# A change to a kernel

A Trainium2 kernel in Tile. Each change is traced through the code before it is run; then its result is given, and at the end why.

## The inputs

From the reference program:

~~~python
D_MODEL = 1024
BATCH = 1
SEQ = 512
DEPTH = 1
MEM_LEN = 256
MIX_WIDTH = D_MODEL
HGRN_WIDTH = MIX_WIDTH // 2
MLSTM_WIDTH = MIX_WIDTH - HGRN_WIDTH
HGRN_HEADS = 4
HGRN_HEAD_DIM = HGRN_WIDTH // HGRN_HEADS
MLSTM_HEADS = 4
MLSTM_HEAD_DIM = MLSTM_WIDTH // MLSTM_HEADS
CONV_WIDTH = 5
XATTN_HEADS = 4
XATTN_HEAD_DIM = D_MODEL // XATTN_HEADS
D_FF = 4 * D_MODEL
CHUNK = 64
NORM_EPS = 1e-6
MLSTM_FGATE_BIAS = 3.0
IN_SPLITS = (HGRN_WIDTH, HGRN_WIDTH, HGRN_WIDTH, HGRN_WIDTH, HGRN_WIDTH,
             MLSTM_WIDTH, MLSTM_WIDTH, MLSTM_WIDTH, MLSTM_WIDTH,
             MLSTM_HEADS, MLSTM_HEADS, MLSTM_HEADS, MLSTM_HEADS)
D_IN = 5 * HGRN_WIDTH + 4 * MLSTM_WIDTH + 4 * MLSTM_HEADS
kernel_name = "bidir_hgrn2_mlstm_hybrid_encoder"
_drawn_inputs = setup_inputs
def setup_inputs(seed: int = 0) -> dict:
    key = jax.random.key(seed)
    ks = jax.random.split(key, 20)
    def nrm(k, shape, scale):
        return jax.random.normal(k, shape, jnp.float32) * scale
    def gain(k, shape):
        return 1.0 + 0.05 * jax.random.normal(k, shape, jnp.float32)
    fgate_offset = jnp.concatenate([jnp.zeros((D_IN - 2 * MLSTM_HEADS,), jnp.float32),
                                    jnp.full((2 * MLSTM_HEADS,), MLSTM_FGATE_BIAS, jnp.float32)])
    return {
        "x": nrm(ks[0], (BATCH, SEQ, D_MODEL), 1.0),
        "mem": nrm(ks[1], (BATCH, MEM_LEN, D_MODEL), 1.0),
        "norm_mix": gain(ks[2], (DEPTH, D_MODEL)),
        "norm_xattn": gain(ks[3], (DEPTH, D_MODEL)),
        "norm_mem": gain(ks[4], (DEPTH, D_MODEL)),
        "norm_mlp": gain(ks[5], (DEPTH, D_MODEL)),
        "norm_final": gain(ks[6], (D_MODEL,)),
        "w_in": nrm(ks[7], (DEPTH, D_MODEL, D_IN), D_MODEL ** -0.5),
        "b_in": nrm(ks[8], (DEPTH, D_IN), 0.02) + fgate_offset,
        "hgrn_lb_logits": nrm(ks[9], (2, DEPTH, HGRN_WIDTH), 0.5),
        "hgrn_norm": gain(ks[10], (DEPTH, HGRN_WIDTH)),
        "mlstm_conv_w": nrm(ks[11], (DEPTH, CONV_WIDTH, 2 * MLSTM_WIDTH), CONV_WIDTH ** -0.5),
        "mlstm_conv_b": nrm(ks[12], (DEPTH, 2 * MLSTM_WIDTH), 0.02),
        "mlstm_norm": gain(ks[13], (DEPTH, MLSTM_WIDTH)),
        "w_out": nrm(ks[14], (DEPTH, MIX_WIDTH, D_MODEL), MIX_WIDTH ** -0.5),
        "w_xq": nrm(ks[15], (DEPTH, D_MODEL, D_MODEL), D_MODEL ** -0.5),
        "w_xkv": nrm(ks[16], (DEPTH, D_MODEL, 2 * D_MODEL), D_MODEL ** -0.5),
        "w_xo": nrm(ks[17], (DEPTH, D_MODEL, D_MODEL), D_MODEL ** -0.5),
        "w_up": nrm(ks[18], (DEPTH, D_MODEL, D_FF), D_MODEL ** -0.5),
        "w_down": nrm(ks[19], (DEPTH, D_FF, D_MODEL), D_FF ** -0.5),
    }
def setup_inputs(seed=0):
    import zlib
    import numpy as np
    out = dict(_drawn_inputs(seed))
    spreads = {}
    factors = {'norm_xattn': 8.0,
     'norm_mem': 8.0,
     'hgrn_norm': 2.713,
     'mlstm_conv_b': 8.0,
     'mlstm_norm': 3.136,
     'norm_mlp': 6.197}
    for name, (base, spread) in spreads.items():
        noise = np.random.default_rng([zlib.crc32(name.encode()), seed]).standard_normal(out[name].shape)
        drawn = base * np.exp(spread * noise) if base else spread * noise
        out[name] = __import__('jax').numpy.asarray(drawn.astype(out[name].dtype))
    for name, factor in factors.items():
        out[name] = (out[name] * factor).astype(out[name].dtype)
    return out
~~~

## The kernel

This version passes the check below.

~~~python
from contextlib import ExitStack
from itertools import chain
import numpy as np
import concourse.bass as bass
import concourse.tile as tile
from concourse import mybir
from concourse._compat import with_exitstack
F32 = mybir.dt.float32
F32R = mybir.dt.float32r
U8 = mybir.dt.uint8
AF = mybir.ActivationFunctionType
ALU = mybir.AluOpType
AX = mybir.AxisListType
PSUM = bass.MemoryType.PSUM
P = 128
S = 512
D = 1024
M = 256
KT = D // P
NT = S // P
NH = 4
EPS = 1e-6
NEG = -1.0e30
KSCALE = float(128 ** -0.5)
XSCALE = float(256 ** -0.5)
V_XATTN, V_MEM, V_MLP = 0, 8, 16
V_Q, V_FF, V_FB, V_G = 24, 28, 32, 36
V_MQK, V_MO, V_GATE = 40, 48, 52
V_HN, V_MN = 53, 57
V_CW, V_CB, V_LB = 61, 101, 109
NV = 117
C_ID, C_MF, C_MB, C_SEL, NC1 = 0, 128, 256, 384, 392
C_INC, C_SUF, C_ISUF, C_PRE, C_ONE = 0, 128, 256, 384, 512
NC_ = NC1 + 640
LEVELS = (1, 2, 4, 8, 16, 32, 64)
def _split_order():
    def d(m, c0, n):
        return [("d", m, 0, c0 + P * i) for i in range(n)]
    def t(m, k0, c0, n=4):
        return [("t", m, k0 + 2 * i, c0) for i in range(n)]
    seq = t("in", 0, 1536) + [("d", "gate", 0, 0)]
    for g in (0, 512, 1024, 2048):
        seq += d("in", g, 2)
    for g in (0, 512, 1024):
        seq += d("in", g + 256, 2)
    seq += d("in", 2560, 2) + d("in", 3072, 2) + d("in", 2304, 2)
    seq += t("in", 0, 3584) + d("in", 4096, 2) + d("in", 4352, 2)
    seq += d("in", 2816, 2) + d("in", 3328, 2)
    seq += d("kv", 0, 8) + t("kv", 0, 1024) + t("kv", 0, 1536)
    seq += t("out", 0, 0) + t("out", 0, 512)
    seq += d("xq", 0, 8)
    seq += t("xo", 0, 0) + t("xo", 0, 512)
    for f in range(4):
        for j in range(4):
            seq += d("up", 1024 * f + P * j, 1) + d("up", 1024 * f + P * (j + 4), 1)
        for g in range(2):
            seq += [("t", "down", 8 * f + 2 * g + k, c) for k in (0, 4) for c in (0, 512)]
    return seq
SEQ = _split_order()
SIDX = {key: i for i, key in enumerate(SEQ)}
@with_exitstack
def trunk(ctx: ExitStack, tc: tile.TileContext, x, mem, wpk, vec, cst, lmask, rmask, rows, out):
    nc = tc.nc
    big = ctx.enter_context(tc.tile_pool(name="big", bufs=1))
    sb = ctx.enter_context(tc.tile_pool(name="sb", bufs=1))
    psm = ctx.enter_context(tc.tile_pool(name="psm", bufs=4, space=PSUM))
    pss = ctx.enter_context(tc.tile_pool(name="pss", bufs=4, space=PSUM))
    v, sc, gp, pe = nc.vector, nc.scalar, nc.gpsimd, nc.tensor
    cnt = [0]
    def nm(s):
        cnt[0] += 1
        return f"{s}_{cnt[0]}"
    def T(tag, w, bufs, dt=F32):
        return (sb if w == 516 else big).tile([P, w], dt, tag=tag, name=nm(tag), bufs=bufs)
    def mmb():
        return psm.tile([P, 512], F32, tag="mm", name=nm("mm"))
    def smb():
        return pss.tile([P, 512], F32, tag="sm", name=nm("sm"))
    def tiny(w):
        return sb.tile([P, w], F32, tag=f"tiny{w}", name=nm("tiny"), bufs=2 if w == 8 else 6)
    def ap(t, off, *dims):
        a = t[:, :]
        return bass.AP(a.tensor, a.offset + off, [list(a.ap[0])] + [list(d) for d in dims])
    A16 = lambda: T("as", 2560, 2)
    A4 = lambda dt=F32: T("a4", 1024, 10, dt)
    T2 = lambda: T("t2", 516, 5)
    G4 = lambda dt=F32: T("gate", 1024, 2, dt)
    RG = lambda: T("rg", 1024, 1)
    VV = lambda: T("vv", 516, 8)
    XT = lambda: [T("xT", 4096, 2, F32R) for _ in range(2)]
    YT1 = lambda dt=F32R: T("yT", 1024, 8, dt)
    hl = lambda t: (t[:, 0:512], t[:, 512:1024])
    cs = sb.tile([P, NC1], F32, name="cs")
    vc = sb.tile([P, NV], F32, name="vc")
    lm = sb.tile([P, len(LEVELS) * P], U8, name="lm")
    ident = cs[:, C_ID:C_ID + P]
    grow1 = RG()
    xin = [A16(), A16()]
    xtile = [xin[t // 2][:, (t % 2) * 1024:(t % 2) * 1024 + 1024] for t in range(4)]
    misc = sb.tile([P, 64], F32, name="misc")
    nh = misc[:, 0:1]
    nh0 = misc[:, 1:2]
    gp.memset(nh0, -0.5)
    sc.activation(nh, nh0, AF.Copy)
    def load_x(t):
        nc.sync.dma_start(out=xtile[t], in_=x[t * P:t * P + P, :])
    load_x(0)
    nc.scalar.dma_start(out=grow1[0:1, :], in_=rows[0:1, :])
    nc.scalar.dma_start(out=cs, in_=cst[:, 0:NC1])
    one1 = misc[0:1, 63:64]
    gp.memset(one1, 1.0)
    gmix = [mmb(), mmb()]
    for g in range(2):
        pe.matmul(gmix[g], lhsT=one1.to_broadcast([1, P]), rhs=grow1[0:1, g * 512:g * 512 + 512], start=True, stop=True)
    def small_setup():
        lmf = A4()
        nc.sync.dma_start(out=vc, in_=vec)
        nc.sync.dma_start(out=lmf[:, 0:len(LEVELS) * P], in_=lmask)
        v.tensor_copy(lm, lmf[:, 0:len(LEVELS) * P])
        le, lr = tiny(8), tiny(8)
        lg = vc[:, V_LB:V_LB + 8]
        v.tensor_tensor(out=le, in0=lg, in1=lg, op=ALU.subtract)
        sc.activation(le, le, AF.Exp)
        v.reciprocal(lr, le)
        v.tensor_tensor(out=le, in0=le, in1=lr, op=ALU.mult)
        v.tensor_tensor(out=lb[:, 0:8], in0=le, in1=le, op=ALU.subtract)
        v.tensor_scalar(out=lb[:, 8:16], in0=lb[:, 0:8], scalar1=-1.0, scalar2=1.0, op0=ALU.mult, op1=ALU.add)
        v.tensor_copy(selr, cs[:, C_SEL:C_SEL + 8])
        v.tensor_scalar(out=negb, in0=vc[:, V_FF:V_FF + 8], scalar1=-1.0, scalar2=None, op0=ALU.mult)
    selr = sb.tile([P, 8], F32R, name="selr")
    lb = misc[:, 10:26]
    negb = misc[:, 2:10]
    def rstd_of(ss, w, n):
        ms = tiny(w)
        v.tensor_scalar(out=ms, in0=ss, scalar1=1.0 / n, scalar2=EPS, op0=ALU.mult, op1=ALU.add)
        r = tiny(w)
        gp.tensor_tensor(out=r, in0=ms, in1=nh.to_broadcast([P, w]), op=ALU.pow)
        return r, ms
    chains = []
    turn = [0]
    rate = [1]
    def tick():
        for _ in range(rate[0]):
            tick1()
    def tick1():
        if chains:
            turn[0] += 1
            g = chains[turn[0] % min(2, len(chains))]
            try:
                next(g)
            except StopIteration:
                chains.remove(g)
    def drain():
        while chains:
            tick()
    st_tiles, hl_tiles = {}, {}
    def load(i):
        if i >= len(SEQ) or i in st_tiles or SEQ[i][1] == "down":
            return
        t = T("st", 1024, 3)
        nc.sync.dma_start(out=t, in_=wpk[i])
        st_tiles[i] = t
    def split(i):
        if i >= len(SEQ) or i in hl_tiles or SEQ[i][1] == "down":
            return
        load(i)
        s = st_tiles[i]
        hi, lo = T("wh", 1024, 3, F32R), T("wl", 1024, 3, F32R)
        split_out(hi, lo, s)
        hl_tiles[i] = (hi, lo)
    def weights(key):
        i = SIDX[key]
        with (tc.high_priority() if i > 2 else ExitStack()):
            for n in range(i, i + 3):
                split(n)
            load(i + 3)
        return hl_tiles[i]
    def split_out(dst_hi, dst_lo, src):
        sc.activation(dst_hi, src, AF.Copy)
        v.tensor_tensor(out=dst_lo, in0=src, in1=dst_hi.bitcast(F32), op=ALU.subtract)
    def mm3(ps, ah, al, bh, bl, first, last):
        pe.matmul(ps, lhsT=ah, rhs=bh, start=first, stop=False)
        pe.matmul(ps, lhsT=ah, rhs=bl, start=False, stop=False)
        pe.matmul(ps, lhsT=al, rhs=bh, start=False, stop=last)
    def xk(tiles, n=512):
        o = []
        for k in range(8):
            t = tiles[k // 4]
            b = (k % 4) * 2 * n
            o.append((t[:, b:b + n], t[:, b + n:b + 2 * n]))
        return o
    def proj_d(mat, c0, xs, n=512, count=2):
        for j in range(count):
            wh, wl = weights(("d", mat, 0, c0 + P * j))
            ps = mmb()
            for k in range(8):
                z = slice(k * P, k * P + P)
                mm3(ps[:, :n], wh[:, z], wl[:, z], xs[k][0], xs[k][1], k == 0, k == 7)
                if k == 3:
                    tick()
            yield ps
            tick()
    def proj_t(mat, k0, c0, xs, ntile=4, pre=None, late=False):
        acc = [mmb() for _ in range(ntile)]
        def part(t, q, w):
            for k in range(2):
                kk = 2 * q + k
                xh, xl = xs[kk][0][:, t * P:t * P + P], xs[kk][1][:, t * P:t * P + P]
                z = slice(k * 512, k * 512 + 512)
                mm3(acc[t], xh, xl, w[0][:, z], w[1][:, z], kk == 0, kk == 7)
        for q in range(2 if late else 3):
            w = weights(("t", mat, k0 + 2 * q, c0))
            for t in range(ntile):
                part(t, q, w)
                if t % 2 == 1:
                    tick()
        if pre is not None:
            pre()
        tail = [(q, weights(("t", mat, k0 + 2 * q, c0))) for q in range(2 if late else 3, 4)]
        for t in range(ntile):
            for q, w in tail:
                part(t, q, w)
            yield t, acc[t]
            if t % 2 == 1:
                tick()
    xT = XT()
    load(0)
    load_x(1)
    load_x(2)
    load(1)
    load_x(3)
    junk = G4()
    for t in range(4):
        xt = xtile[t]
        ss = tiny(1)
        sc.activation(junk, xt, AF.Square, accum_out=ss)
        r, _ = rstd_of(ss, 1, D)
        with tc.high_priority():
            for g in range(2):
                xg = xt[:, g * 512:g * 512 + 512]
                v.scalar_tensor_tensor(out=xg, in0=xg, scalar=r, in1=gmix[g], op0=ALU.mult, op1=ALU.mult)
                ps = smb()
                for k in range(4):
                    pe.transpose(ps[:, k * P:k * P + P], xg[:, k * P:k * P + P], ident)
                p3 = ps[:, :].rearrange("p (k t) -> p k t", t=P)
                split_out(ap(xT[g], t * P, [1024, 4], [1, P]), ap(xT[g], 512 + t * P, [1024, 4], [1, P]), p3)
        if t < 2:
            split(t)
    small_setup()
    xs = xk(xT)
    vh = []
    def bias_row(i):
        b = T2()
        nc.sync.dma_start(out=b[:, 0:512], in_=rows[1 + i // 2:2 + i // 2, (i % 2) * 512:(i % 2) * 512 + 512].to_broadcast([P, 512]))
        return b
    bvh = bias_row(0)
    for t, ps in proj_t("in", 0, 1536, xs):
        d = VV()
        v.tensor_tensor(out=d[:, 0:512], in0=ps, in1=bvh[:, 0:512], op=ALU.add)
        vh.append(d)
    ys = [None] * 8
    def hgrn_evac(p, which, psums, st):
        for j, ps in psums:
            h = 2 * p + j
            if which == 0:
                sg = T2()
                bq = vc[:, V_Q + h:V_Q + h + 1]
                sc.activation(sg[:, 0:512], ps, AF.Sigmoid, bias=bq)
                qt = T2()
                v.scalar_tensor_tensor(out=qt[:, 0:512], in0=ps, scalar=bq, in1=sg[:, 0:512], op0=ALU.add, op1=ALU.mult)
                st[h] = {"q": qt}
            else:
                dr = which - 1
                s_ = st[h]
                if dr == 0:
                    s_["f"], s_["k"] = A4(), A4()
                z = slice(dr * 512, dr * 512 + 512)
                c = dr * 4 + h
                sg = s_["f"][:, z]
                sc.activation(sg, ps, AF.Sigmoid, bias=vc[:, V_FF + c:V_FF + c + 1])
                kk = s_["k"][:, z]
                sc.activation(kk, ps, AF.Sigmoid, bias=negb[:, c:c + 1], scale=-1.0)
                oml, lbc = lb[:, 8 + c:9 + c], lb[:, c:c + 1]
                v.tensor_scalar(out=sg, in0=sg, scalar1=oml, scalar2=lbc, op0=ALU.mult, op1=ALU.add)
                v.tensor_scalar(out=kk, in0=kk, scalar1=oml, scalar2=None, op0=ALU.mult)
    def hgrn_chain(h, s_):
        q, f, k = s_["q"], s_["f"], s_["k"]
        q2 = A4()
        v.tensor_tensor(out=q2[:, 0:512], in0=q[:, 0:512], in1=f[:, 512:1024], op=ALU.mult)
        v.tensor_tensor(out=q2[:, 512:1024], in0=q[:, 0:512], in1=f[:, 0:512], op=ALU.mult)
        A = A16()
        Adiag = ap(A, 0, [512 + P, 4], [1, P])
        kc = T2()
        v.tensor_tensor(out=kc[:, 0:512], in0=k[:, 0:512], in1=k[:, 512:1024], op=ALU.add)
        yield
        ps = smb()
        for w in range(4):
            z = slice(w * P, w * P + P)
            pe.matmul(ps[:, z], lhsT=kc[:, z], rhs=q[:, z], start=True, stop=True)
        sc.activation(Adiag, ps[:, :].rearrange("p (w t) -> p w t", t=P), AF.Copy)
        def kcomb(L):
            t = T2()
            sc.activation(t[:, 0:512].rearrange("p (b e j) -> p b e j", e=2, j=L),
                          ap(k, 0, [2 * L, 512 // (2 * L)], [512 + L, 2], [1, L]), AF.Copy)
            return t
        kc = kcomb(1)
        yield
        for li, L in enumerate(LEVELS):
            ps = smb()
            for w in range(4):
                z = slice(w * P, w * P + P)
                pe.matmul(ps[:, z], lhsT=kc[:, z],
                          rhs=ap(q2, w * P, [2 * L, P // (2 * L)], [512 + L, 2], [1, L]), start=True, stop=True)
            update(q2, k, f, L)
            if L < 64:
                kc = kcomb(2 * L)
            v.copy_predicated(Adiag, lm[:, li * P:li * P + P].unsqueeze(1).to_broadcast([P, 4, P]),
                              ps[:, :].rearrange("p (w t) -> p w t", t=P))
            yield
        ps = smb()
        for b in range(2):
            w0, w1 = slice(b * 256, b * 256 + P), slice(b * 256 + P, b * 256 + 256)
            pe.matmul(ps[:, b * 256 + P:b * 256 + 256], lhsT=k[:, w0], rhs=q2[:, 512 + b * 256 + P:512 + b * 256 + 256], start=True, stop=True)
            pe.matmul(ps[:, b * 256:b * 256 + P], lhsT=k[:, 512 + b * 256 + P:512 + b * 256 + 256], rhs=q2[:, w0], start=True, stop=True)
        sc.activation(ap(A, P, [1024 + 256, 2], [1, P]), ap(ps, P, [256, 2], [1, P]), AF.Copy)
        sc.activation(ap(A, 512, [1024 + 256, 2], [1, P]), ap(ps, 0, [256, 2], [1, P]), AF.Copy)
        update(q2, k, f, 128)
        yield
        for dr in range(2):
            ps = smb()
            for i in range(2):
                if dr == 0:
                    pe.matmul(ps[:, i * 256:i * 256 + 256], lhsT=k[:, i * P:i * P + P], rhs=q2[:, 768:1024], start=True, stop=True)
                else:
                    pe.matmul(ps[:, i * 256:i * 256 + 256], lhsT=k[:, 768 + i * P:768 + i * P + P], rhs=q2[:, 0:256], start=True, stop=True)
            dst = ap(A, 256, [512, 2], [1, 256]) if dr == 0 else ap(A, 1024, [512, 2], [1, 256])
            sc.activation(dst, ps[:, :].rearrange("p (i t) -> p i t", t=256), AF.Copy)
        yield
        ps = smb()
        for t in range(4):
            for s in range(4):
                pe.matmul(ps[:, t * P:t * P + P], lhsT=A[:, s * 512 + t * P:s * 512 + t * P + P],
                          rhs=vh[s][:, h * P:h * P + P], start=(s == 0), stop=(s == 3))
        o = T2()
        sc.activation(o[:, 0:512], ps, AF.Copy)
        yield
        yield from head_out(o, s_["gate"], V_HN + h, h)
    def update(q2, k, f, L):
        nb = 512 // (2 * L)
        if L == 128:
            qa, ta = ap(q2, 0, [896, 2], [1, P]), ap(f, 640, [-384, 2], [0, P])
            v.tensor_tensor(out=qa, in0=qa, in1=ta, op=ALU.mult)
            ka, tb = ap(k, 0, [896, 2], [1, P]), ap(f, 128, [640, 2], [0, P])
            v.tensor_tensor(out=ka, in0=ka, in1=tb, op=ALU.mult)
            return
        qa = ap(q2, 0, [512 + L, 2], [2 * L, nb], [1, L])
        ta = ap(f, 512 + L, [-(512 + L), 2], [2 * L, nb], [0, L])
        v.tensor_tensor(out=qa, in0=qa, in1=ta, op=ALU.mult)
        ka = ap(k, 0, [512 + L, 2], [2 * L, nb], [1, L])
        tb = ap(f, L, [512 - L, 2], [2 * L, nb], [0, L])
        v.tensor_tensor(out=ka, in0=ka, in1=tb, op=ALU.mult)
        if L < 128:
            fa = ap(f, 0, [512, 2], [2 * L, nb])
            fb = ap(f, L, [512, 2], [2 * L, nb])
            v.tensor_tensor(out=fa, in0=fa, in1=fb, op=ALU.mult)
    def head_out(o, gate, gcol, idx):
        junk = T2()
        ss = tiny(4)
        for t in range(4):
            z = slice(t * P, t * P + P)
            sc.activation(junk[:, z], o[:, z], AF.Square, accum_out=ss[:, t:t + 1])
        r, _ = rstd_of(ss, 4, P)
        v.tensor_tensor(out=o[:, 0:512].rearrange("p (t e) -> p t e", e=P),
                        in0=o[:, 0:512].rearrange("p (t e) -> p t e", e=P),
                        in1=r.unsqueeze(2).to_broadcast([P, 4, P]), op=ALU.mult)
        yield
        ps = smb()
        for t in range(4):
            z = slice(t * P, t * P + P)
            pe.transpose(ps[:, z], o[:, z], ident)
        v.scalar_tensor_tensor(out=gate, in0=ps, scalar=vc[:, gcol:gcol + 1], in1=gate, op0=ALU.mult, op1=ALU.mult)
        ys[idx] = hl(YT1())
        split_out(ys[idx][0], ys[idx][1], gate)
        yield
    ml = {}
    def gates_proj():
        gh, gl = weights(("d", "gate", 0, 0))
        ps = mmb()
        for k in range(8):
            z = slice(k * P, k * P + P)
            mm3(ps, gh[:, z], gl[:, z], xs[k][0], xs[k][1], k == 0, k == 7)
        grow = A4()
        sc.activation(grow[:, 0:512], ps, AF.Identity, bias=vc[:, V_GATE:V_GATE + 1])
        ml["grow"] = grow
    def gates_chain():
        grow = ml["grow"]
        ps = smb()
        for t in range(4):
            pe.transpose(ps[:, t * P:t * P + P], grow[:, t * P:t * P + P], ident)
        gt = sb.tile([P, 64], F32, name="gt")
        v.tensor_copy(gt[:, :].rearrange("p (w g h) -> p w g h", g=4, h=4), ap(ps, 0, [P, 4], [32, 4], [1, 4]))
        ig = ap(gt, 0, [16, 4], [1, 8])
        z = ap(gt, 8, [16, 4], [1, 8])
        w3 = lambda t: t[:, :].rearrange("p (w c) -> p w c", c=8)
        az, u, s, s2, pl = tiny(32), tiny(32), tiny(32), tiny(32), tiny(32)
        v.scalar_tensor_tensor(out=w3(az), in0=z, scalar=-1.0, in1=z, op0=ALU.mult, op1=ALU.min)
        sc.activation(u, az, AF.Exp)
        v.tensor_scalar(out=s, in0=u, scalar1=2.0, scalar2=None, op0=ALU.add)
        v.reciprocal(s, s)
        v.tensor_tensor(out=s, in0=s, in1=u, op=ALU.mult)
        v.tensor_tensor(out=s2, in0=s, in1=s, op=ALU.mult)
        v.tensor_scalar(out=pl, in0=s2, scalar1=1.0 / 17, scalar2=1.0 / 15, op0=ALU.mult, op1=ALU.add)
        for n in (13, 11, 9, 7, 5, 3, 1):
            v.tensor_tensor(out=pl, in0=pl, in1=s2, op=ALU.mult)
            v.tensor_scalar(out=pl, in0=pl, scalar1=1.0 / n, scalar2=None, op0=ALU.add)
        v.scalar_tensor_tensor(out=pl, in0=pl, scalar=-2.0, in1=s, op0=ALU.mult, op1=ALU.mult)
        lf = tiny(32)
        v.scalar_tensor_tensor(out=w3(lf), in0=z, scalar=0.0, in1=w3(pl), op0=ALU.min, op1=ALU.add)
        for _ in range(4):
            yield
        tri = A4()
        nc.sync.dma_start(out=tri[:, 0:640], in_=cst[:, NC1:NC_])
        pb = smb()
        for i, c in enumerate((C_INC, C_SUF, C_ISUF, C_PRE, C_ONE)):
            pe.matmul(pb[:, i * 32:i * 32 + 32], lhsT=tri[:, c:c + P], rhs=lf, start=True, stop=True)
        bd = sb.tile([P, 128], F32, name="bd")
        b4 = lambda g, w, dr: bd[:, g * 32 + w * 8 + dr * 4:g * 32 + w * 8 + dr * 4 + 4]
        bg = lambda g, dr: ap(bd, g * 32 + dr * 4, [8, 4], [1, 4])
        pg = lambda i, dr: ap(pb, i * 32 + dr * 4, [8, 4], [1, 4])
        igd = lambda dr: ap(gt, dr * 4, [16, 4], [1, 4])
        for dr in range(2):
            v.tensor_tensor(out=bg(0, dr), in0=igd(dr), in1=pg(2 * dr, dr), op=ALU.subtract)
            v.tensor_tensor(out=bg(1, dr), in0=igd(dr), in1=pg(2 * dr + 1, dr), op=ALU.add)
        tot = lambda w, dr: pb[:, 128 + w * 8 + dr * 4:128 + w * 8 + dr * 4 + 4]
        gp.memset(bd[:, 64:128], 0.0)
        for w in (0, 1):
            v.tensor_tensor(out=b4(2, w, 0), in0=b4(1, w, 0), in1=tot(w + 1, 0), op=ALU.add)
            v.tensor_tensor(out=b4(2, 3 - w, 1), in0=b4(1, 3 - w, 1), in1=tot(2 - w, 1), op=ALU.add)
        v.tensor_tensor(out=b4(3, 0, 0), in0=b4(2, 0, 0), in1=tot(2, 0), op=ALU.add)
        v.tensor_tensor(out=b4(3, 3, 1), in0=b4(2, 3, 1), in1=tot(1, 1), op=ALU.add)
        ml["bd"] = lambda g, w, dr, h: bd[:, g * 32 + w * 8 + dr * 4 + h:g * 32 + w * 8 + dr * 4 + h + 1]
        yield
        lp = A4()
        gp.memset(lp[:, 0:512], 0.0)
        for dr in range(2):
            v.tensor_copy(ap(lp, dr * 32, [P, 4], [1, 4]), ap(lf, dr * 4, [8, 4], [1, 4]))
        ps = smb()
        for t in range(4):
            pe.transpose(ps[:, t * P:t * P + P], lp[:, t * P:t * P + P], ident)
        lrow = grow[:, 512:1024]
        sc.activation(lrow[0:64, 0:512], ps[0:64, :], AF.Copy)
        rm = lp[:, 512:1024]
        nc.sync.dma_start(out=rm[0:64, 0:512], in_=rmask)
        yield
        fm = A4()
        Fr, mr = fm[:, 0:512], fm[:, 512:1024]
        gp.memset(Fr[0:64, 0:512], 0.0)
        gp.memset(mr[0:64, 0:512], 0.0)
        def rows_ap(t, dr):
            a = t[0:4, 0:512] if dr == 0 else t[32:36, 0:512]
            if dr == 0:
                return a
            return bass.AP(a.tensor, a.offset + 511, [list(a.ap[0]), [-1, 512]])
        for dr in range(2):
            v.tensor_tensor_scan(out=rows_ap(mr, dr), data0=rows_ap(lrow, dr), data1=rows_ap(grow, dr),
                                 initial=0.0, op0=ALU.add, op1=ALU.max)
            v.tensor_tensor_scan(out=rows_ap(Fr, dr), data0=rows_ap(rm, dr), data1=rows_ap(lrow, dr),
                                 initial=0.0, op0=ALU.mult, op1=ALU.add)
        yield
        v.tensor_tensor(out=Fr[0:64, 0:512], in0=Fr[0:64, 0:512], in1=mr[0:64, 0:512], op=ALU.subtract)
        ar = big.tile([64, 1024], F32R, name="ar")
        split_out(ar[:, 0:512], ar[:, 512:1024], Fr[0:64, 0:512])
        ml["ar"] = ar
        ps = smb()
        for t in range(4):
            pe.transpose(ps[:, t * 64:t * 64 + 64], mr[0:64, t * P:t * P + P], ident[0:64, 0:64])
        em = sb.tile([P, 32], F32, name="em")
        sc.activation(em[:, :].rearrange("p (w g h) -> p w g h", g=2, h=4), ap(ps, 0, [64, 4], [32, 2], [1, 4]), AF.Exp, scale=-1.0)
        ml["em"] = em
        yield
    mv = []
    def mv_proj():
        b = bias_row(1)
        for t, ps in proj_t("in", 0, 3584, xs):
            d = VV()
            gp.memset(ap(d, P, [129, 4], [1, 1]), 1.0)
            v.tensor_tensor(out=ap(d, 0, [129, 4], [1, P]), in0=ps[:, :].rearrange("p (h e) -> p h e", e=P),
                            in1=b[:, 0:512].rearrange("p (h e) -> p h e", e=P), op=ALU.add)
            mv.append(d)
    mq = {}
    def conv_evac(h, isk, ps):
        c = (4 if isk else 0) + h
        pad = T2()
        gp.memset(pad[:, 0:2], 0.0)
        gp.memset(pad[:, 514:516], 0.0)
        sc.activation(pad[:, 2:514], ps, AF.Identity, bias=vc[:, V_MQK + c:V_MQK + c + 1])
        acc = T2()
        a = acc[:, 0:512]
        cw = lambda j: vc[:, V_CW + j * 8 + c:V_CW + j * 8 + c + 1]
        v.tensor_scalar(out=a, in0=pad[:, 0:512], scalar1=cw(0), scalar2=vc[:, V_CB + c:V_CB + c + 1], op0=ALU.mult, op1=ALU.add)
        for j in range(1, 5):
            v.scalar_tensor_tensor(out=a, in0=pad[:, j:j + 512], scalar=cw(j), in1=a, op0=ALU.mult, op1=ALU.add)
        sg = pad[:, 0:512]
        sc.activation(sg, a, AF.Sigmoid)
        if not isk:
            mq[h] = YT1(F32)
        v.scalar_tensor_tensor(out=mq[h][:, isk * 512:isk * 512 + 512], in0=a, scalar=KSCALE if isk else 1.0,
                               in1=sg, op0=ALU.mult, op1=ALU.mult)
    def mlstm_chain(h, gate):
        q, k = mq[h][:, 0:512], mq[h][:, 512:1024]
        St = A16()
        bcol, ar, em = ml["bd"], ml["ar"], ml["em"]
        for dr in range(2):
            pa = smb()
            lw = selr[0:64, dr * 4 + h:dr * 4 + h + 1].to_broadcast([64, P])
            pe.matmul(pa, lhsT=lw, rhs=ar[:, 0:512], start=True, stop=False)
            pe.matmul(pa, lhsT=lw, rhs=ar[:, 512:1024], start=False, stop=True)
            am = T2()
            cm = cs[:, C_MF + dr * P:C_MF + dr * P + P]
            v.tensor_tensor(out=am[:, 0:512].rearrange("p (w t) -> p w t", t=P), in0=pa[:, :].rearrange("p (w t) -> p w t", t=P),
                            in1=cm.unsqueeze(1).to_broadcast([P, 4, P]), op=ALU.add)
            for ws in range(4):
                for wt in (range(ws, 4) if dr == 0 else range(0, ws + 1)):
                    gap = abs(wt - ws)
                    col = ws * 640 + ((wt - ws) * P if dr == 0 else (4 - ws) * P + wt * P)
                    src = (am if gap == 0 else pa)[:, wt * P:wt * P + P]
                    sc.activation(St[:, col:col + P], src, AF.Exp, bias=bcol(gap, ws, dr, h))
            yield
        for ws in range(4):
            ps = smb()
            pe.matmul(ps, lhsT=k[:, ws * P:ws * P + P], rhs=q, start=True, stop=True)
            nf = 512 - ws * P
            a = St[:, ws * 640:ws * 640 + nf]
            v.tensor_tensor(out=a, in0=a, in1=ps[:, ws * P:512], op=ALU.mult)
            a = St[:, ws * 640 + nf:ws * 640 + 640]
            v.tensor_tensor(out=a, in0=a, in1=ps[:, 0:(ws + 1) * P], op=ALU.mult)
            if ws % 2 == 1:
                yield
        ho = T2()
        for wt in range(4):
            ps = smb()
            for dr in range(2):
                wss = list(range(0, wt + 1)) if dr == 0 else list(range(wt, 4))
                for i, ws in enumerate(wss):
                    col = ws * 640 + ((wt - ws) * P if dr == 0 else (4 - ws) * P + wt * P)
                    pe.matmul(ps[:, dr * 129:dr * 129 + 129], lhsT=St[:, col:col + P], rhs=mv[ws][:, h * 129:h * 129 + 129],
                              start=(i == 0), stop=(i == len(wss) - 1))
            den = ap(ps, P, [129, 2], [1, 1])
            e2 = ap(em, wt * 8 + h, [4, 2], [1, 1])
            nd = tiny(2)
            n3 = nd[:, :].unsqueeze(2)
            v.tensor_scalar(out=n3, in0=den, scalar1=-1.0, scalar2=None, op0=ALU.mult)
            v.tensor_tensor(out=n3, in0=n3, in1=den, op=ALU.max)
            v.tensor_tensor(out=n3, in0=n3, in1=e2, op=ALU.max)
            rd = tiny(2)
            v.reciprocal(rd, nd)
            z = slice(wt * P, wt * P + P)
            sc.activation(ho[:, z], ps[:, 0:P], AF.Copy, scale=rd[:, 0:1])
            v.scalar_tensor_tensor(out=ho[:, z], in0=ps[:, 129:257], scalar=rd[:, 1:2], in1=ho[:, z], op0=ALU.mult, op1=ALU.add)
            if wt % 2 == 1:
                yield
        yield from head_out(ho, gate, V_MN + h, 4 + h)
    hst = {}
    def hgrn_proj(p):
        for which, g in enumerate((0, 512, 1024)):
            for j, ps in enumerate(proj_d("in", g + 256 * p, xs)):
                hgrn_evac(p, which, [(j, ps)], hst)
    def gate_proj(c0, bcol, silu, buf=G4):
        gt = buf()
        for j, ps in enumerate(proj_d("in", c0, xs)):
            g = gt[:, j * 512:j * 512 + 512]
            b = vc[:, bcol + j:bcol + j + 1]
            sc.activation(g, ps, AF.Sigmoid, bias=b)
            if silu:
                v.scalar_tensor_tensor(out=g, in0=ps, scalar=b, in1=g, op0=ALU.add, op1=ALU.mult)
        return gt
    def qk_proj(p):
        for isk in range(2):
            for j, ps in enumerate(proj_d("in", 2560 + 512 * isk + 256 * p, xs)):
                conv_evac(2 * p + j, isk, ps)
                yield
    def hgrn_gate(p):
        gt = gate_proj(2048 + 256 * p, V_G + 2 * p, True)
        for j in range(2):
            hst[2 * p + j]["gate"] = gt[:, j * 512:j * 512 + 512]
    def hgrn_start(p):
        for j in range(2):
            chains.append(hgrn_chain(2 * p + j, hst[2 * p + j]))
    def mlstm_start(p, gt):
        for j in range(2):
            chains.append(mlstm_chain(2 * p + j, gt[:, j * 512:j * 512 + 512]))
    gates_proj()
    chains.append(gates_chain())
    hgrn_proj(0)
    drain()
    hgrn_start(0)
    hgrn_gate(0)
    hgrn_proj(1)
    list(qk_proj(0))
    hgrn_gate(1)
    drain()
    hgrn_start(1)
    for _ in range(4):
        tick()
    rate[0] = 2
    mv_proj()
    rate[0] = 1
    mo0 = gate_proj(4096, V_MO, False, RG)
    mo1 = gate_proj(4352, V_MO + 2, False)
    mt = [A4(), A4()]
    for t in range(2):
        a = mt[t]
        nc.sync.dma_start(out=a, in_=mem[t * P:t * P + P, :])
        s2_ = tiny(2)
        for c in range(2):
            jk = smb()
            sc.activation(jk, a[:, c * 512:c * 512 + 512], AF.Square, accum_out=s2_[:, c:c + 1])
        ss = tiny(1)
        v.tensor_tensor(out=ss, in0=s2_[:, 0:1], in1=s2_[:, 1:2], op=ALU.add)
        r, _ = rstd_of(ss, 1, D)
        v.tensor_scalar(out=a, in0=a, scalar1=r, scalar2=None, op0=ALU.mult)
    drain()
    mlstm_start(0, mo0)
    memT = [A4(F32R) for _ in range(4)]
    ms = [(memT[k // 2][:, (k % 2) * 512:(k % 2) * 512 + 256], memT[k // 2][:, (k % 2) * 512 + 256:(k % 2) * 512 + 512])
          for k in range(8)]
    for k in range(8):
        ps = smb()
        for t in range(2):
            pe.transpose(ps[:, t * P:t * P + P], mt[t][:, k * P:k * P + P], ident)
        g = vc[:, V_MEM + k:V_MEM + k + 1]
        hi, lo = ms[k]
        sc.activation(hi, ps[:, 0:256], AF.Copy, scale=g)
        v.scalar_tensor_tensor(out=lo, in0=ps[:, 0:256], scalar=g, in1=hi.bitcast(F32), op0=ALU.mult, op1=ALU.subtract)
    list(qk_proj(1))
    mlstm_start(1, mo1)
    kT = [A4(F32R) for _ in range(4)]
    for i in range(4):
        for j, ps in enumerate(proj_d("kv", 256 * i, ms, 256)):
            split_out(kT[i][:, j * 512:j * 512 + 256], kT[i][:, j * 512 + 256:j * 512 + 512], ps[:, :256])
    mvx = {}
    for c in range(2):
        for t, ps in proj_t("kv", 0, 1024 + 512 * c, ms, 2):
            d = A4(F32R)
            split_out(d[:, 0:512], d[:, 512:1024], ps)
            mvx[t, c] = d
    drain()
    xr = {}
    for c in range(2):
        for t in range(4):
            xr[t, c] = VV()[:, 0:512]
            nc.sync.dma_start(out=xr[t, c], in_=x[t * P:t * P + P, c * 512:c * 512 + 512])
    def stats(ssum, t, c):
        junk = T2()
        sc.activation(junk[:, 0:512], xr[t, c], AF.Square, accum_out=ssum[:, 2 * t + c:2 * t + c + 1])
    def proj_res(mat, k0, src, tgt, st, pre=None):
        for c in range(2):
            for t, ps in proj_t(mat, k0, 512 * c, src, pre=pre if c == 0 else None):
                v.tensor_tensor(out=xr[t, c], in0=ps, in1=xr[t, c], op=ALU.add)
                stats(st, t, c)
                transp(tgt, t, c)
    def transp(tgt, t, c):
        dst, gcol = tgt
        ps = smb()
        for k in range(4):
            pe.transpose(ps[:, k * P:k * P + P], xr[t, c][:, k * P:k * P + P], ident)
        for k in range(4):
            g = vc[:, gcol + 4 * c + k:gcol + 4 * c + k + 1]
            hi = dst[c][:, k * 1024 + t * P:k * 1024 + t * P + P]
            lo = dst[c][:, k * 1024 + 512 + t * P:k * 1024 + 512 + t * P + P]
            sc.activation(hi, ps[:, k * P:k * P + P], AF.Copy, scale=g)
            v.scalar_tensor_tensor(out=lo, in0=ps[:, k * P:k * P + P], scalar=g, in1=hi.bitcast(F32), op0=ALU.mult, op1=ALU.subtract)
    def rstd_tok(st, n=1.0):
        s4 = tiny(4)
        v.tensor_tensor(out=s4[:, :].unsqueeze(2), in0=ap(st, 0, [2, 4], [1, 1]), in1=ap(st, 1, [2, 4], [1, 1]), op=ALU.add)
        ms_ = tiny(4)
        v.tensor_scalar(out=ms_, in0=s4, scalar1=1.0 / D, scalar2=EPS, op0=ALU.mult, op1=ALU.add)
        return ms_
    st1 = misc[:, 26:34]
    x2T = XT()
    proj_res("out", 0, ys, (x2T, V_XATTN), st1)
    x2 = xk(x2T)
    ms1 = rstd_tok(st1)
    esc = misc[:, 50:58]
    gp.tensor_tensor(out=esc[:, 0:4], in0=ms1, in1=nh.to_broadcast([P, 4]), op=ALU.pow)
    v.tensor_scalar(out=esc[:, 0:4], in0=esc[:, 0:4], scalar1=XSCALE, scalar2=None, op0=ALU.mult)
    v.tensor_scalar(out=esc[:, 4:8], in0=esc[:, 0:4], scalar1=-1.0, scalar2=None, op0=ALU.mult)
    os_ = [None] * 8
    qd = {}
    def xattn_chain(h):
        sp = [smb(), smb()]
        for t in range(4):
            ps = sp[t // 2][:, (t % 2) * 256:(t % 2) * 256 + 256]
            for j in range(2):
                qh, ql = qd[h][j][:, t * P:t * P + P], qd[h][j][:, 512 + t * P:512 + t * P + P]
                kh, kl = kT[h][:, j * 512:j * 512 + 256], kT[h][:, j * 512 + 256:j * 512 + 512]
                mm3(ps, qh, ql, kh, kl, j == 0, j == 1)
        mx, sm, rs = tiny(4), tiny(4), tiny(4)
        prs = []
        for u in range(2):
            v.tensor_reduce(out=mx[:, 2 * u:2 * u + 2], in_=sp[u][:, :].rearrange("p (t k) -> p t k", k=256), op=ALU.max, axis=AX.X)
            v.tensor_tensor(out=mx[:, 2 * u:2 * u + 2], in0=mx[:, 2 * u:2 * u + 2], in1=esc[:, 4 + 2 * u:6 + 2 * u], op=ALU.mult)
            pr = T2()
            for i in range(2):
                t = 2 * u + i
                sc.activation(pr[:, i * 256:i * 256 + 256], sp[u][:, i * 256:i * 256 + 256], AF.Exp, bias=mx[:, t:t + 1],
                              scale=esc[:, t:t + 1], accum_out=sm[:, t:t + 1])
            v.reciprocal(rs[:, 2 * u:2 * u + 2], sm[:, 2 * u:2 * u + 2])
            for i in range(2):
                z = pr[:, i * 256:i * 256 + 256]
                v.tensor_scalar(out=z, in0=z, scalar1=rs[:, 2 * u + i:2 * u + i + 1], scalar2=None, op0=ALU.mult)
            prs.append(pr)
        yield
        pp = [smb(), smb()]
        for t in range(4):
            for j in range(2):
                c = (t % 2) * 256 + j * P
                pe.transpose(pp[j][:, t * P:t * P + P], prs[t // 2][:, c:c + P], ident)
        pT = T("as", 2560, 2, F32R)
        for j in range(2):
            split_out(pT[:, j * 1024:j * 1024 + 512], pT[:, j * 1024 + 512:j * 1024 + 1024], pp[j])
        yield
        for j in range(2):
            ps = mmb() if h < 2 else smb()
            for kt in range(2):
                vt = mvx[kt, h // 2]
                e0 = (h % 2) * 256 + j * P
                mm3(ps, vt[:, e0:e0 + P], vt[:, 512 + e0:512 + e0 + P], pT[:, kt * 1024:kt * 1024 + 512],
                    pT[:, kt * 1024 + 512:kt * 1024 + 1024], kt == 0, kt == 1)
            d = YT1()
            split_out(d[:, 0:512], d[:, 512:1024], ps)
            os_[2 * h + j] = hl(d)
    for h in range(4):
        qd[h] = []
        for ps in proj_d("xq", 256 * h, x2):
            d = YT1()
            split_out(d[:, 0:512], d[:, 512:1024], ps)
            qd[h].append(d)
        chains.append(xattn_chain(h))
    st2 = misc[:, 34:42]
    x3T = XT()
    proj_res("xo", 0, os_, (x3T, V_MLP), st2, drain)
    x3 = xk(x3T)
    ms2 = rstd_tok(st2)
    r4 = tiny(4)
    gp.tensor_tensor(out=r4, in0=ms2, in1=nh.to_broadcast([P, 4]), op=ALU.pow)
    rrow = RG()
    def rms_row():
        ps = smb()
        for t in range(4):
            pe.transpose(ps[:, t * P:t * P + P], r4[:, t:t + 1].to_broadcast([P, P]), ident)
        sc.activation(rrow[:, 0:512], ps, AF.Copy)
    ORDER = ("P1", "P2", "P6", "P5", "P7", "P3", "P4")
    JOBS = [("P1", 0), ("P2", 0), ("P1", 1), ("P2", 1)] + [(p, g) for p in ORDER[2:] for g in range(2)]
    raw, jobs_hl = {}, {}
    def raw_load(f, n):
        if n == 0 or n == 2:
            t = A16()
            raw[f, n], raw[f, n + 1] = t[:, 0:1024], t[:, 1024:2048]
        elif n >= 4:
            raw[f, n] = (G4() if n < 6 else A4())[:, :]
        g, kc = divmod(n, 4)
        i = SIDX["t", "down", 8 * f + 2 * g + 4 * (kc // 2), 512 * (kc % 2)]
        nc.sync.dma_start(out=raw[f, n], in_=wpk[i])
    def source(f, p, g):
        b11, b12, b21, b22 = [raw[f, 4 * g + n] for n in range(4)]
        sub = lambda o, a, b: v.tensor_tensor(out=o, in0=a, in1=b, op=ALU.subtract)
        if p == "P1":
            return b11
        if p == "P2":
            return b21
        if p == "P3":
            return b22
        if p == "P5":
            sub(b11, b22, raw[f, g, "T2"])
            return b11
        if p == "P6":
            return raw[f, g, "T2"]
        if p == "P7":
            return b12
        sub(b21, b21, raw[f, g, "T2"])
        return b21
    def early_sums(f, g):
        b11, b12, b21, b22 = [raw[f, 4 * g + n] for n in range(4)]
        v.tensor_tensor(out=b12, in0=b22, in1=b12, op=ALU.subtract)
        t2 = raw[f, g, "T2"] = A4()[:, :]
        v.tensor_tensor(out=t2, in0=b12, in1=b11, op=ALU.add)
    def job(f, n):
        if n >= len(JOBS):
            if f < 3:
                split(SIDX["d", "up", 0, 1024 * (f + 1)] + n - len(JOBS))
            return None
        if (f, n) not in jobs_hl:
            s_ = source(f, *JOBS[n])
            hi, lo = T("wh", 1024, 3, F32R), T("wl", 1024, 3, F32R)
            split_out(hi, lo, s_)
            jobs_hl[f, n] = (hi, lo)
        return jobs_hl[f, n]
    def finish(t, r, first):
        o = 1 - first
        sc.activation(xr[t, first], xr[t, first], AF.Copy, scale=r)
        (nc.scalar if t == 3 else nc.sync).dma_start(out=out[t * P:t * P + P, first * 512:first * 512 + 512], in_=xr[t, first])
        z = xr[t, o]
        v.scalar_tensor_tensor(out=z, in0=z, scalar=r, in1=gfin[:, o * 512:o * 512 + 512], op0=ALU.mult, op1=ALU.mult)
        nc.sync.dma_start(out=out[t * P:t * P + P, o * 512:o * 512 + 512], in_=z)
    st3 = misc[:, 42:50]
    pieces = {}
    def add_to(t, c, ps, fin=False):
        z = xr[t, c]
        v.tensor_tensor(out=z, in0=ps, in1=z, op=ALU.add)
        if not fin:
            return
        stats(st3, t, c)
        if t not in pieces:
            pieces[t] = c
            v.tensor_tensor(out=z, in0=z, in1=gfin[:, c * 512:c * 512 + 512], op=ALU.mult)
            return
        s1 = tiny(1)
        v.tensor_tensor(out=s1, in0=st3[:, 2 * t:2 * t + 1], in1=st3[:, 2 * t + 1:2 * t + 2], op=ALU.add)
        r, _ = rstd_of(s1, 1, D)
        finish(t, r, pieces[t])
    for f in range(4):
        sta = []
        for p in range(4):
            a = []
            for j in range(2):
                ps, = proj_d("up", 1024 * f + P * (p + 4 * j), x3, count=1)
                for n in ((0, 1), (2, 3), (4,), (5,), (6,), (7,), (), ())[2 * p + j]:
                    raw_load(f, n)
                if p == 3 and j == 1:
                    with tc.high_priority():
                        job(f, 0)
                        job(f, 1)
                if f == 0 and p == 0 and j == 0:
                    rms_row()
                y = T2()[:, 0:512]
                v.scalar_tensor_tensor(out=y, in0=ps, scalar=0.0, in1=rrow[:, 0:512], op0=ALU.max, op1=ALU.mult)
                sc.activation(y, y, AF.Square)
                a.append(y)
            if p % 2 == 0:
                a11 = A4(F32R)
            o = (p % 2) * 512
            e = {}
            h, l = a11[:, o:o + 256], a11[:, o + 256:o + 512]
            split_out(h, l, a[0][:, 0:256])
            e["P1"] = (h, l)
            kb = A4(F32R)
            split_out(kb[:, 0:512], kb[:, 512:1024], a[1])
            e["P2"], e["P4"] = [(kb[:, u:u + 256], kb[:, 512 + u:768 + u]) for u in (0, 256)]
            sa, sb_ = T2()[:, 0:512], T2()[:, 0:512]
            s1, s2, s3, s4 = sa[:, 0:256], sa[:, 256:512], sb_[:, 0:256], sb_[:, 256:512]
            x1, x2_, x3_, x4 = a[0][:, 0:256], a[0][:, 256:512], a[1][:, 0:256], a[1][:, 256:512]
            v.tensor_tensor(out=s1, in0=x2_, in1=x4, op=ALU.add)
            v.tensor_tensor(out=s2, in0=s1, in1=x1, op=ALU.subtract)
            v.tensor_tensor(out=s3, in0=x1, in1=x2_, op=ALU.subtract)
            v.tensor_tensor(out=s4, in0=x3_, in1=s2, op=ALU.subtract)
            ya, yb = YT1(), YT1()
            split_out(ya[:, 0:512], ya[:, 512:1024], sa)
            split_out(yb[:, 0:512], yb[:, 512:1024], sb_)
            e["P5"], e["P6"] = [(ya[:, u:u + 256], ya[:, 512 + u:768 + u]) for u in (0, 256)]
            e["P7"], e["P3"] = [(yb[:, u:u + 256], yb[:, 512 + u:768 + u]) for u in (0, 256)]
            sta.append(e)
            if p % 2 == 1:
                early_sums(f, p // 2)
        fin = f == 3
        if fin:
            gfin = RG()
            nc.sync.dma_start(out=gfin, in_=rows[3:4, :].to_broadcast([P, D]))
        X, Y, Z = [smb(), smb()], [mmb(), mmb()], [smb(), smb()]
        bank = {"P1": X, "P2": Y, "P5": Z, "P6": X, "P3": Z, "P7": X, "P4": X}
        into = {"P1": [(0, 0)], "P2": [(0, 0)], "P5": [(2, 1)], "P6": [(0, 1)], "P3": [(0, 1)], "P7": [(2, 1)], "P4": [(2, 0)]}
        last = {"P2", "P3", "P7", "P4"}
        def product(p, g, u, w, first, end):
            for k in range(2):
                ah, al = [t[:, u * P:u * P + P] for t in sta[2 * g + k][p]]
                bh, bl = [t[:, k * 512:k * 512 + 512] for t in w]
                new = first and k == 0 and p in ("P1", "P2", "P5")
                fl = dict(skip_group_check=True)
                ps = bank[p][u]
                pe.matmul(ps, lhsT=ah, rhs=bh, start=new, stop=False, **fl)
                pe.matmul(ps, lhsT=ah, rhs=bl, start=False, stop=False, **fl)
                pe.matmul(ps, lhsT=al, rhs=bh, start=False, stop=end and k == 1, **fl)
        def ahead(n):
            with tc.high_priority():
                for m in range(n, n + 3):
                    job(f, m)
            return job(f, n)
        n = 0
        while n < len(JOBS):
            p, g = JOBS[n]
            if p == "P4":
                ws = [ahead(n), ahead(n + 1)]
                for u in range(2):
                    for g in range(2):
                        product(p, g, u, ws[g], False, g == 1)
                    add_to(2 + u, 0, bank[p][u], fin)
                n += 2
                continue
            w = ahead(n)
            for u in range(2):
                product(p, g, u, w, g == 0, g == 1)
                if g == 1:
                    for t0, c in into[p]:
                        add_to(t0 + u, c, bank[p][u], fin and p in last)
            n += 1
def _consts():
    i = np.arange(P)
    tau, s = i[:, None], i[None, :]
    c = np.zeros((P, NC_), np.float32)
    c[:, C_ID:C_ID + P] = tau == s
    c[:, NC1 + C_INC:NC1 + C_INC + P] = tau <= s
    c[:, NC1 + C_SUF:NC1 + C_SUF + P] = tau > s
    c[:, NC1 + C_ISUF:NC1 + C_ISUF + P] = tau >= s
    c[:, NC1 + C_PRE:NC1 + C_PRE + P] = tau < s
    c[:, NC1 + C_ONE:NC1 + C_ONE + P] = 1.0
    c[:, C_MF:C_MF + P] = np.where(tau <= s, 0.0, NEG)
    c[:, C_MB:C_MB + P] = np.where(tau >= s, 0.0, NEG)
    for j in range(8):
        c[j if j < 4 else 28 + j, C_SEL + j] = 1.0
    lmask = np.zeros((P, len(LEVELS) * P), np.float32)
    for n, L in enumerate(LEVELS):
        lmask[:, n * P:n * P + P] = (tau // (2 * L) == s // (2 * L)) & (tau // L != s // L)
    rmask = np.ones((64, S), np.float32)
    rmask[:32, 0::P] = 0.0
    rmask[32:, P - 1::P] = 0.0
    return c, lmask, rmask
def kernel(**inputs):
    import concourse.bacc as _bacc
    from concourse.bass_utils import run_bass_kernel_spmd as _run
    g = {k: np.asarray(a) for k, a in inputs.items()}
    f32 = np.float32
    x, mem = g["x"][0], g["mem"][0]
    mats = {"in": g["w_in"][0], "kv": g["w_xkv"][0], "out": g["w_out"][0], "xq": g["w_xq"][0],
            "xo": g["w_xo"][0], "up": g["w_up"][0], "down": g["w_down"][0]}
    b_in = g["b_in"][0]
    wg = np.zeros((D, P), f32)
    gb = np.zeros((P,), f32)
    for n in range(4):
        wg[:, 32 * n:32 * n + 4] = mats["in"][:, 4608 + 4 * n:4612 + 4 * n]
        gb[32 * n:32 * n + 4] = b_in[4608 + 4 * n:4612 + 4 * n]
    mats["gate"] = wg
    wpk = np.empty((len(SEQ), P, 1024), f32)
    for i, (kind, m, k0, c0) in enumerate(SEQ):
        W = mats[m]
        if kind == "d":
            wpk[i] = W[:, c0:c0 + P].reshape(8, P, P).transpose(1, 0, 2).reshape(P, 1024)
        else:
            wpk[i] = W[k0 * P:k0 * P + 256, c0:c0 + 512].reshape(2, P, 512).transpose(1, 0, 2).reshape(P, 1024)
    vec = np.zeros((P, NV), f32)
    def put(c, a):
        a = np.asarray(a).reshape(-1, P)
        vec[:, c:c + a.shape[0]] = a.T
    put(V_XATTN, g["norm_xattn"][0])
    put(V_MEM, g["norm_mem"][0])
    put(V_MLP, g["norm_mlp"][0])
    put(V_Q, b_in[0:512])
    put(V_FF, b_in[512:1024])
    put(V_FB, b_in[1024:1536])
    put(V_G, b_in[2048:2560])
    put(V_MQK, b_in[2560:3584])
    put(V_MO, b_in[4096:4608])
    put(V_GATE, gb)
    put(V_HN, g["hgrn_norm"][0])
    put(V_MN, g["mlstm_norm"][0])
    for j in range(5):
        put(V_CW + 8 * j, g["mlstm_conv_w"][0, j])
    put(V_CB, g["mlstm_conv_b"][0])
    put(V_LB, g["hgrn_lb_logits"][:, 0])
    cst, lmask, rmask = _consts()
    rows = np.zeros((4, D), f32)
    rows[0] = g["norm_mix"][0]
    rows[1, 0:512] = b_in[1536:2048]
    rows[1, 512:1024] = b_in[3584:4096]
    rows[3] = g["norm_final"]
    nc = _bacc.Bacc("TRN2", target_bir_lowering=False, num_devices=1)
    arrays, args = {}, []
    for name, a in (("x", x), ("mem", mem), ("wpk", wpk), ("vec", vec), ("cst", cst),
                    ("lmask", lmask), ("rmask", rmask), ("rows", rows)):
        a = np.ascontiguousarray(a)
        arrays[f"in_{name}"] = a
        args.append(nc.dram_tensor(f"in_{name}", a.shape, mybir.dt.from_np(a.dtype), kind="ExternalInput").ap())
    o = nc.dram_tensor("out_0", (S, D), F32, kind="ExternalOutput").ap()
    with tile.TileContext(nc) as tc:
        trunk(tc, *args, o)
    r = _run(nc, [arrays], core_ids=[0])
    return np.asarray(r.results[0]["out_0"]).reshape(1, S, D)
~~~

## The check

Each version is built for the chip and then run in the instruction-level simulator with its race detector on. The run must end, and the outputs must be finite and agree with the reference within bounds. A version can fail by a data race, a semaphore race, a deadlock, NaN or inf, wrong values, a read of memory that it has not written, or a refusal by the build. The simulator fills memory that was never written with NaN and refuses most reads of bytes that still belong to an earlier tile. Tile gives a tile its slot at its first write; tiles of one tag take their slots in the order in which the code first writes them, while other ready work may be reordered; a deadlock over slots is found when the kernel is built.

## Change 1, to the kernel above

~~~diff
--- before.py
+++ after.py
@@ -308,9 +308,15 @@
         for li, L in enumerate(LEVELS):
             ps = smb()
             for w in range(4):
-                z = slice(w * P, w * P + P)
-                pe.matmul(ps[:, z], lhsT=kc[:, z],
-                          rhs=ap(q2, w * P, [2 * L, P // (2 * L)], [512 + L, 2], [1, L]), start=True, stop=True)
+                for j in range(2):
+                    ks = kc[:, w * P + 64 * j:w * P + 64 * j + 64]
+                    if L == 64:
+                        i = 1 - j
+                        rhs = q2[:, w * P + i * 576:w * P + i * 576 + 64]
+                    else:
+                        i = j
+                        rhs = ap(q2, w * P + 64 * i, [2 * L, 64 // (2 * L)], [512 + L, 2], [1, L])
+                    pe.matmul(ps[64 * j:64 * j + 64, w * P + 64 * i:w * P + 64 * i + 64], lhsT=ks, rhs=rhs, start=True, stop=True)
             update(q2, k, f, L)
             if L < 64:
                 kc = kcomb(2 * L)
~~~

### Trace

1. One hunk, in the `LEVELS` loop of `hgrn_chain`. The single 128×128 matmul per window `w` becomes two 64×64 matmuls, `j` = 0, 1. It touches `kc` (tag `t2`, read), `q2` (tag `a4`, read) and `ps` (tag `sm`, one PSUM bank, written at partitions `64*j:64*j+64`, columns `w*P+64*i` onward, 64 wide). No tile, tag or `yield` is added or removed.

2. Legality of operands. `ks = kc[:, w*P+64*j : +64]` is [128, 64] fp32 starting at partition 0, so K = 128 and M = 64. `rhs` also starts at partition 0 with 128 partitions. The output starts at partition 0 or 64. The Trainium skill, "TensorE: Matmul & The Clock Gate", states that the column tile follows the output's start partition, at 0/32/64/96, and the row tile follows the operands' start. Both matmuls use row tile 0, so the hazard of different row tiles in one bank does not arise. Whether the builder accepts an fp32 matmul with output at partition 64 is not shown in the printed lines; this remains a small risk of refusal.

3. The `rhs` pattern for L < 64, `i = j`. With L = 1, w = 0, j = 0: offset 0, dims [2, 32], [513, 2], [1, 1], 64 elements. With L = 32, w = 3, j = 1: offset 448, dims [64, 1], [544, 2], [1, 32], reading columns 448..479 and 992..1023. The highest index is 1023 in a 1024-wide tile, and both halves of `q2` were written at the top of the chain. The old pattern's blocks of 2L never straddle column 64 for L ≤ 32, so these are the same elements as its half `i`.

4. The `rhs` slice for L = 64, `i = 1 - j`. The old pattern was [128, 1], [576, 2], [1, 64]: half 0 at `w*P`, half 1 at `w*P + 576`. The new slice `w*P + i*576` matches; for w = 3, i = 1 it is 960..1023, in bounds.

5. Do the kept blocks cover the mask? `lmask` is `(tau // (2L) == s // (2L)) & (tau // L != s // L)`. For L ≤ 32 a true entry has both indices in one 2L block, hence in one 64 half: the diagonal blocks, `i = j`. For L = 64 true entries lie in opposite halves: `i = 1 - j`. Every selected element is computed with the same operands as before.

6. Accumulation flags. Each matmul has `start=True, stop=True`. The Trainium skill, "PSUM — Partial Sum Buffer", states that the first-matmul flag clears bits rather than data, and that unwritten bytes keep their old contents. Nothing accumulates here, so the eight outputs do not disturb each other.

7. What is written in `ps`? For L = 1, w = 0: partitions 0..63 × columns 0..63 and partitions 64..127 × columns 64..127. For w = 3: partitions 0..63 × columns 384..447 and partitions 64..127 × columns 448..511. For L = 64 the opposite blocks are written. In each level, 8 × 64 × 64 = 32768 of the 65536 elements of the fresh tile are written.

8. What is read from `ps`? The unchanged line is `v.copy_predicated(Adiag, lm[...], ps[:, :].rearrange("p (w t) -> p w t", t=P))`. Its source pattern spans all 128 partitions × 512 columns. The mask decides which elements reach `Adiag`; it does not shrink the source access pattern. At L = 1 the read includes partitions 0..63 × columns 64..127, which no instruction has written under this tile's name. `ps = smb()` is a new tile at every level and has no memset.

9. Who owns those bytes? Tag `sm` has 4 slots. Before the first HGRN level, the `xT` loop allocates 8 `smb()` tiles, each filled across 128 × 512 by four transposes, and `gates_chain` allocates more. All four banks have therefore held earlier tiles, and the unwritten half still belongs to one of them. The simulator refuses such a read, first at head 0, L = 1, whichever bank is assigned.

10. Remaining places. `update(q2, k, f, L)` writes `q2` on VectorE after the matmuls read it, and Tile tracks that dependency as for any accessor. The order of first writes in `sm`, `t2` and `a4` is unchanged because no allocation moved, so no new slot cycle appears. SBUF and PSUM use do not grow. Masked-off stale values would not reach `Adiag`, so NaN or wrong values are not the expected symptom.

11. Weighing. The arithmetic is equivalent on every masked-in element (steps 3 to 6). A build refusal (step 2) would come earliest but no printed rule supports it. The whole-bank read of a half-written tile (steps 7 to 9) occurs on every schedule. The forecast is a refused read of bytes still held by an earlier `sm` tile, at the first `copy_predicated`; a pass would need the simulator to check only the masked-in source elements.

Verdict before the run: it reads memory that it has not written, or goes out of bounds (chance of passing: 12 in 100).

### Result

The version read memory that it had not written, or went out of bounds.

~~~text
RuntimeError: Attempt to read data for psum tensor sm_133_787 (id: 31) accessed memory that's potentially conflicting with
  - sm_93_541 (line 78, id: 21)
~~~

## Trying a fix

Steps 7 to 9 found this fault. `sm_133_787`, id 31, is the half-written PSUM tile being read; `sm_93_541`, line 78, id 21, is the earlier owner. The unchanged `copy_predicated` spans the whole bank, so its source must be restricted to the written 64 by 64 blocks.

~~~diff
--- before.py
+++ after.py
@@ -321,6 +321,10 @@
             if L < 64:
                 kc = kcomb(2 * L)
-            v.copy_predicated(Adiag, lm[:, li * P:li * P + P].unsqueeze(1).to_broadcast([P, 4, P]),
-                              ps[:, :].rearrange("p (w t) -> p w t", t=P))
+            for j in range(2):
+                i = 1 - j if L == 64 else j
+                r = slice(64 * j, 64 * j + 64)
+                v.copy_predicated(ap(A[r, :], 64 * i, [512 + P, 4], [1, 64]),
+                                  lm[r, li * P + 64 * i:li * P + 64 * i + 64].unsqueeze(1).to_broadcast([64, 4, 64]),
+                                  ap(ps[r, :], 64 * i, [P, 4], [1, 64]))
             yield
         ps = smb()
~~~

Each copy reads partitions `64*j` onward and columns `w*P+64*i` onward, exactly the blocks the eight matmuls write. Steps 3 to 5 hold, so every masked-in element is still copied. Output, mask and source of each copy start at the same partition, 0 or 64. No tile or slot is added. The remaining risks are the helper `ap` on a partition slice, and wrong values from the partition-64 matmuls, which the first fault could have hidden; both look small. Chance of passing: 90 in 100.

The patched version passed the check.

The check confirms the block-wise copies and the build's acceptance of fp32 outputs at partition 64; the patched version was not run on a chip. The patch cures the fault: source, mask and destination now name exactly the written blocks, and all the narrowed level matmuls stay. It adds one instruction per level, since one predicated copy becomes two. No other printed reader of a level's `ps` needs mending.

## Why change 1 failed

The deciding rule is the checker's: it refuses most reads, a predicated copy's source included, of bytes that still belong to an earlier tile, and bytes of a reused slot do so until the new tile writes them. Before the change, four 128×128 matmuls filled the bank ahead of each predicated copy.

Only the checker should object (not run on a chip): the Trainium skill, "PSUM — Partial Sum Buffer", says unwritten bytes keep old data and stay readable, and `lmask` is 0 on every unwritten block.

The trace in hindsight. Steps 7 to 9 decided the case and hold. The recount of tile names agrees with "first at head 0, L = 1", and places the owner in `gates_chain`, at the tile of the `lp` transposes, four `sm` allocations earlier; step 9 left that open. The indices of steps 3 and 4 (448..479, 992..1023, 960..1023) recompute correctly. Step 2 rested on unprinted builder behaviour; the run shows the build accepts the fp32 matmul output at partition 64. Step 11's doubt is settled: the simulator checks masked-off source elements too. The trace named no second fault, and the patched version keeps the same level matmuls and passes, which supports steps 3 to 6 in the simulator.

To carry over. When a write, here a matmul's output, is narrowed to part of a pooled tile, compare every later reader's source pattern with the blocks still written. A predicated copy's mask does not narrow what the simulator counts as read.
